# A change to a kernel

A Trainium2 kernel in Tile. Each change is traced through the code before it is run; then its result is given, and at the end why.

## The inputs

From the reference program:

~~~python
D_MODEL = 1024
BATCH = 1
SEQ = 512
DEPTH = 2
N_MIXERS = 2
RMS_EPS = 1e-6
ROPE_THETA = 10000.0
Q_BLOCK = 128
MAX_POS_OFFSET = 4096
DA_HEADS = 8
DA_QK_DIM = 64
DA_V_DIM = 2 * DA_QK_DIM
DA_WIDTH = DA_HEADS * DA_V_DIM
MLA_HEADS = 8
MLA_Q_LORA = 384
MLA_KV_LORA = 256
MLA_NOPE = 128
MLA_ROPE = 64
MLA_V = 128
MLA_WIDTH = MLA_HEADS * MLA_V
MLA_IN = MLA_Q_LORA + MLA_KV_LORA + MLA_ROPE + MLA_WIDTH
DEPTH_2 = 1
D_MIX = D_MODEL
HEAD_DIM = 64
D_ATTN = D_MIX // 2
N_HEADS = D_ATTN // HEAD_DIM
D_CONV = D_MIX - D_ATTN
D_IN = 3 * D_ATTN + 2 * D_CONV
CONV_WIDTH = 31
DILATED_BRANCHES = ((128, 1), (512, 4), (2048, 16))
ATTN_BLOCK = 128
N_GROUPS = 4
EXPERTS_PER_GROUP = 8
N_EXPERTS = N_GROUPS * EXPERTS_PER_GROUP
TOP_K_INNER = 2
D_EXPERT = D_MODEL // 2
MOE_BLOCK = 256
NORM_EPS = 1e-6
N_MOD = 6
_drawn_inputs = setup_inputs
def setup_inputs(seed=0):
    out = dict(first_inputs(seed))
    for name, value in second_inputs(seed + 1).items():
        if name != "x":
            out[name + "_2"] = value
    return out
def setup_inputs(seed=0):
    import zlib
    import numpy as np
    out = dict(_drawn_inputs(seed))
    spreads = {}
    factors = {'norm_g0': 4.371,
     'lam_q1': 4.156,
     'lam_k1': 5.876,
     'lam_q2': 8.0,
     'lam_k2': 8.0,
     'subln_g': 5.071,
     'ada_b1': 3.972,
     'norm_g1': 7.307,
     'q_a_norm_g': 8.0,
     'kv_a_norm_g': 6.588,
     'b_mod_2': 4.143,
     'g_norm1_2': 8.0,
     'conv_b_2': 8.0,
     'conv_ln_g_2': 8.0,
     'conv_ln_b_2': 8.0,
     'g_norm2_2': 4.768,
     'b_router_group_2': 5.712,
     'b_router_expert_2': 8.0}
    for name, (base, spread) in spreads.items():
        noise = np.random.default_rng([zlib.crc32(name.encode()), seed]).standard_normal(out[name].shape)
        drawn = base * np.exp(spread * noise) if base else spread * noise
        out[name] = __import__('jax').numpy.asarray(drawn.astype(out[name].dtype))
    for name, factor in factors.items():
        out[name] = (out[name] * factor).astype(out[name].dtype)
    return out
~~~

## The kernel

This version passes the check below. Parts that the changes do not touch are left out, as marked.

~~~python
import math
from contextlib import ExitStack
import numpy as np
import concourse.bass as bass
import concourse.tile as tile
from concourse import mybir
from concourse._compat import with_exitstack
from concourse.masks import make_identity
F32 = mybir.dt.float32
F32R = mybir.dt.float32r
I32 = mybir.dt.int32
AF = mybir.ActivationFunctionType
# ... lines 13 to 15 left out
P = 128
D = 1024
S = 512
KT = D // P
TT = S // P
# ... lines 21 to 33 left out
def packed_constants():
# ... lines 35 to 46 left out
    for j in range(2):
        for i in range(TT):
            k[:, K_AID + 4 * j + i] = j * S + i * P + np.arange(P) + 1
    half = 32
    inv = np.power(10000.0, -np.arange(half) / half).astype(np.float32)
    k[:, K_INV] = np.tile(inv, 4)
    for i in range(8):
        k[np.arange(P), K_DIAG + i * P + np.arange(P)] = -8.0 * 2.0 ** -(i + 1)
    return k
class Block:
    def __init__(self, ctx, tc, I, out):
        self.tc, self.nc, self.I, self.out = tc, tc.nc, I, out
        self.const = ctx.enter_context(tc.tile_pool(name="const", bufs=1))
        self.ps = ctx.enter_context(tc.tile_pool(name="ps", bufs=1, space=PSUM))
        self.dram = ctx.enter_context(tc.tile_pool(name="dram", bufs=1, space=bass.MemoryType.DRAM))
        self.later = []
# ... lines 63 to 69 stand in the diff
        self.win = [mybir.EngineType.Activation, mybir.EngineType.DVE]
    def bank(self, tag, bufs):
        return self.ps.tile([P, 512], F32, tag=tag, bufs=bufs, name="ps_" + tag)
    def mm(self):
        return self.bank("mm", 4)
    def sc(self):
        return self.bank("sc", 2)
    def tp(self):
        return self.bank("tp", 1)
    def pv(self):
        return self.bank("pv", 1)
    def ring(self):
        self.nring += 1
        more = self.wr2 is not None and self.nring % (self.nraw + 4) >= self.nraw
        pool, bufs = (self.wr2, 4) if more else (self.wr, self.nraw)
        return pool.tile([P, 1024], F32, tag="raw", name="raw", bufs=bufs)
    def load_raw(self, src):
        dims = list(src.shape[1:])
        raw = self.ring()
# ... lines 89 to 98 left out
    def split_w(self, raw, perm=None):
        nc = self.nc
        kt, n = raw.shape[1:]
        hi = self.wr.tile([P, 512], F32R, tag="hi", name="hi")[:, :kt * n].rearrange("p (k n) -> p k n", k=kt)
        lo = self.wr.tile([P, 512], F32R, tag="lo", name="lo")[:, :kt * n].rearrange("p (k n) -> p k n", k=kt)
        if perm is None:
            nc.scalar.copy(hi, raw)
            nc.gpsimd.tensor_tensor(lo, raw, hi, op=ALU.subtract)
        else:
            m, t, i = perm
            r = raw.rearrange("p k (m t i) -> p k m t i", m=m, t=t)
            for j in range(t):
                f = lambda x: x[:, :, j * m * i:(j + 1) * m * i].rearrange("p k (m i) -> p k m i", m=m)
                nc.scalar.copy(f(hi), r[:, :, :, j])
                nc.gpsimd.tensor_tensor(f(lo), r[:, :, :, j], f(hi), op=ALU.subtract)
        return hi, lo
    def weights(self, src, perm=None, seen=None):
        kt = src.shape[1]
        n = int(np.prod(src.shape[2:]))
        big, small = max(1, 1024 // n), max(1, 512 // n)
        for k0 in range(0, kt, big):
            kb = min(big, kt - k0)
            raw = self.load_raw(src[:, k0:k0 + kb])
            for k1 in range(0, kb, small):
# ... lines 123 to 125 left out
                hi, lo = self.split_w(raw[:, k1:k1 + kn, :], perm)
                yield k0 + k1, kn, hi, lo
    def proj_f(self, tiles, src, rhs, perm=None, seen=None):
        nc = self.nc
        kt = src.shape[1]
        w = int(np.prod(src.shape[2:])) // len(tiles)
        for k0, kn, hi, lo in self.weights(src, perm, seen):
            for i, t in enumerate(tiles):
                for k in range(kn):
                    rh, rl = rhs(k0 + k)
                    wh, wl = hi[:, k, i * w:(i + 1) * w], lo[:, k, i * w:(i + 1) * w]
                    first, last = k0 + k == 0, k0 + k == kt - 1
# ... lines 138 to 141 left out
    def scaled(self, pool, A):
        nc = self.nc
        hh = pool.tile([P, KT, S], F32R, tag="hh", name="xh")
        hl = pool.tile([P, KT, S], F32R, tag="hl", name="xl")
# ... lines 146 to 150 left out
    def proj_x(self, src, rhs, B):
# ... lines 152 to 160 left out
        self.drain(self.proj_f(t, src, rhs, seen=seen))
# ... lines 162 to 164 left out
    def proj_t(self, tiles, src, lhs):
        nc = self.nc
        kt = src.shape[1]
        for t in tiles:
            nc.tensor.matmul(t, self.zrow[:, 0:P], self.zrow, start=True, stop=True)
        for k0, kn, hi, lo in self.weights(src):
            for tt in range(TT):
                o = tiles[tt // 2][:, (tt % 2) * 256:(tt % 2) * 256 + 256]
                for k in range(kn):
                    xh, xl = lhs(k0 + k)
                    xh, xl = xh[:, tt * P:(tt + 1) * P], xl[:, tt * P:(tt + 1) * P]
                    wh, wl = hi[:, k, :], lo[:, k, :]
# ... lines 177 to 180 left out
    def acc_t(self, tiles, wts, kt, lhs):
        nc = self.nc
        for tt in range(TT):
            o = tiles[tt // 2][:, (tt % 2) * 256:(tt % 2) * 256 + 256]
            for k in range(kt):
                xh, xl = lhs(k)
                xh, xl = xh[:, tt * P:(tt + 1) * P], xl[:, tt * P:(tt + 1) * P]
                wh, wl = wts(k)
# ... lines 189 to 192 left out
    def split_x(self, hi, lo, src, lo_eng=None):
        nc = self.nc
        nc.scalar.copy(hi, src)
        (lo_eng or nc.vector).tensor_tensor(lo, src, hi, op=ALU.subtract)
    def split_p(self, hi, lo, src, parts=None):
# ... lines 198 to 202 left out
    def setup(self):
        nc, I, const = self.nc, self.I, self.const
        self.ident = const.tile([P, P], F32, name="ident")
# ... lines 206 to 214 left out
        self.silu = [const.tile([P, KT], F32, name=f"silu{i}") for i in range(2)]
        def columns(pool, names, dma, name):
            rows = []
            prow = pool.tile([P, P], F32, name=name)
            at = 0
# ... lines 220 to 321 left out
    def square(self, acc, t, scale=1.0, tag="acc0", bufs=1, add=None, sq=None):
# ... lines 323 to 330 left out
        (add or nc.vector).tensor_tensor(acc, acc, sq, op=ALU.add)
# ... lines 332 to 334 left out
        for i, acc in enumerate(accs):
# ... lines 336 to 341 left out
    def rstd(self, acc, n, eps=EPS, sums=None):
        V = self.nc.vector
# ... lines 344 to 354 left out
        for tt in range(TT):
# ... lines 356 to 359 left out
        V = self.nc.vector
# ... lines 361 to 366 left out
        for _ in range(3):
# ... lines 368 to 371 left out
    def make_h(self, pool, src, rstd, A, B):
        h, steps = self.h_steps(pool, src, rstd, A, B)
        self.drain(steps)
        return h
    def h_steps(self, pool, src, rstd, A, B):
        nc = self.nc
        hh = pool.tile([P, KT, S], F32R, tag="hh", name="hh")
        hl = pool.tile([P, KT, S], F32R, tag="hl", name="hl")
        def steps():
# ... lines 381 to 388 left out
    def rope(self, a, b, rows, pool, twice=False):
# ... lines 390 to 400 left out
        hl = pool.tile([P, 3, 1024], F32R, tag="rhl", name="rhl", bufs=1)
# ... lines 402 to 417 left out
        for kt in range(nk):
# ... lines 419 to 421 left out
    def residual(self, parts, src, gate, x, done=None, early=False, last=None):
        nc = self.nc
        def product(t, w, rhs, ks, start, stop):
            for f2 in range(2):
                for k in ks:
                    rh, rl = rhs(k)
                    wh, wl = (a[:, k, f2 * P:(f2 + 1) * P] for a in w)
                    nc.tensor.matmul(t[f2], wh, rh, start=start and k == ks[0], stop=False)
                    nc.tensor.matmul(t[f2], wh, rl, start=False, stop=False)
                    nc.tensor.matmul(t[f2], wl, rh, start=False, stop=stop and k == ks[-1])
# ... lines 432 to 445 left out
        for half in range(2):
# ... lines 447 to 471 left out
        I = self.I
# ... lines 473 to 480 left out
    def drain(*gens):
        for g in gens:
            for _ in g:
                pass
# ... lines 485 to 498 left out
        while name not in self.mods:
# ... lines 500 to 502 left out
        for _ in range(n):
# ... lines 504 to 512 left out
        for _ in steps:
# ... lines 514 to 527 left out
    def layer0(self):
        nc, tc, I = self.nc, self.tc, self.I
        w = I["w_in0"].rearrange("(k p) f -> p k f", p=P)
        with tc.tile_pool(name="da", bufs=1) as pl, tc.tile_pool(name="dar", bufs=2) as pr:
            units = [{} for _ in range(4)]
            h = self.first_unit(units[0], w, pl, pr)
            with tc.tile_pool(name="sp", bufs=1, side="right") as self.sp:
                self.drain(self.more)
# ... lines 536 to 545 left out
            A = self.affine(self.col["norm_g1"], self.mod("ada1")[:, 8:16], "A1")
# ... lines 547 to 552 left out
        self.acc = [None] if scale is None else [None, None]
# ... lines 554 to 567 left out
    def x_norm(self, out):
        self.drain(out)
# ... lines 570 to 574 left out
        self.rx = self.tmp.tile([P, 512], F32, tag="on", name="rx", bufs=1)
# ... lines 576 to 589 left out
    def da_rope(self, U, part, t, pr):
        hl = self.rope(t[0], t[1], P, pr, twice=(part == 1))
# ... lines 592 to 601 left out
    def first_unit(self, U, w, pl, pr):
        nc, I = self.nc, self.I
        V = nc.vector
        ada = self.const.tile([P, 16], F32, name="ada0")
        A = self.const.tile([P, KT], F32, name="A0")
# ... lines 607 to 609 left out
        h, steps = self.h_steps(pl, self.xT, self.rstd0, A, ada)
# ... lines 611 to 615 left out
        rows = {}
# ... lines 617 to 650 left out
        for j in range(4):
# ... lines 652 to 657 left out
            for part in range(2):
                hi, lo = self.split_w(rqk[:, :, 256 * part:256 * part + 256], (4, 2, 32))
                for i in range(2):
                    for k in range(2):
                        rh, rl = h(2 * j + k)
                        wh, wl = hi[:, k, i * P:(i + 1) * P], lo[:, k, i * P:(i + 1) * P]
                        t, first, last = qk[part][i], j + k == 0, 2 * j + k == KT - 1
# ... lines 665 to 667 left out
            hi, lo = self.split_w(rv[:, j % 2 * 2:j % 2 * 2 + 2, :])
            for tt in range(TT):
                o = vt[tt // 2][:, (tt % 2) * 256:(tt % 2) * 256 + 256]
                for k in range(2):
                    xh, xl = (x[:, tt * P:(tt + 1) * P] for x in h(2 * j + k))
                    wh, wl = hi[:, k, :], lo[:, k, :]
# ... lines 674 to 693 left out
        for kt in range(4):
# ... lines 695 to 698 left out
    def da_att(self, U, u, pl, pr):
# ... lines 700 to 732 left out
        def finish(i):
# ... lines 734 to 743 left out
            if qt == 3:
                o = out["o"]
                on = self.tmp.tile([P, 512], F32, tag="on", name="on", bufs=1)
                acc = self.square(None, o, tag="acc1")
                y = []
                def norm():
                    y.append(self.rstd(acc, 128, sums=sums[hd]))
                    self.drain(U["z"])
                    nc.vector.scalar_tensor_tensor(on, o, self.subg, U["zs"][:, hd, :], op0=ALU.mult, op1=ALU.mult)
                def gated():
                    nc.vector.tensor_tensor(on, on, self.rspread(y[0]), op=ALU.mult)
                    self.split_x(oh[:, hd, :], ol[:, hd, :], on)
# ... lines 756 to 764 left out
    def layer1(self):
        nc, tc, I = self.nc, self.tc, self.I
        w = I["w_in1"].rearrange("(k p) f -> p k f", p=P)
        self.phase = 1
        with tc.tile_pool(name="la", bufs=1) as pl:
# ... lines 770 to 775 left out
            rr = rope.enter_context(tc.tile_pool(name="lrope", bufs=2, side="right"))
            with tc.tile_pool(name="lraw", bufs=1) as pr:
                for name, c0, n, g in (("c", 384, 2, "kv_a_norm_g"), ("q", 0, 3, "q_a_norm_g")):
# ... lines 779 to 786 left out
                    for i in range(0, n if name == "q" else 0, 2):
                        m = min(2, n - i)
                        t = [self.mm() for _ in range(m)]
                        self.drain(self.proj_f(t, w[:, :, c0 + i * P:c0 + (i + m) * P], h))
# ... lines 791 to 794 left out
                    if name == "q":
                        t = self.mm()
                        self.drain(self.proj_f([t], w[:, :, 640:704], h))
# ... lines 798 to 809 left out
                    if name == "q":
# ... lines 811 to 813 left out
                        self.drain(units[0]["z"])
                    lat[name] = lambda k, lh=lh, ll=ll: (lh[:, k, :], ll[:, k, :])
            with ExitStack() as st:
                prs = [st.enter_context(tc.tile_pool(name="lar0", bufs=1))]
                for g in range(2):
                    a, b = self.mm(), self.mm()
                    self.drain(self.proj_f([a, b], wq[:, :, 4 * g:4 * g + 4, 128:192], lat["q"], perm=(4, 2, 32)))
                    hl = self.rope(a, b, P, rr)
                    for m in range(4):
                        self.move_q(qps[:, 4 * g + m, :], hl[32 * m:32 * m + 32])
                self.drain(self.la_proj(units[0], 0, lat, pl, prs[0]))
                self.pull_mods(2)
                rope.close()
                prs.append(st.enter_context(tc.tile_pool(name="lar1", bufs=1)))
# ... lines 828 to 838 left out
                self.drain(self.la_out(units[3], 3, self.x_done(None, self.col["final_norm_g"], prs[0])))
    def la_proj(self, U, hp, lat, pl, pr):
        nc, I = self.nc, self.I
# ... lines 842 to 870 left out
    def la_att(self, U, hp, kps, pl, pr):
# ... lines 872 to 898 left out
        def finish(i):
# ... lines 900 to 909 left out
            if qt == 3:
                self.drain(U["z"])
                on = self.tmp.tile([P, 512], F32, tag="on", name="on", bufs=1)
# ... lines 913 to 917 left out
    def block2(self):
        nc, tc, I = self.nc, self.tc, self.I
        w = I["w_in_2"][0].rearrange("(k p) f -> p k f", p=P)
        wo = I["w_out_2"][0]
        V = nc.vector
# ... lines 923 to 930 left out
        rx = self.tmp.tile([P, 512], F32, tag="on", name="rx", bufs=1)
        nc.scalar.copy(rx, self.rspread(y12))
        A = self.affine(self.col["g_norm1_2"], self.mod("mod0")[:, 8:16], "A2")
        V.tensor_tensor(A, A, g, op=ALU.mult)
        hp = self.hp
        with tc.tile_pool(name="dl", bufs=1) as pl, tc.tile_pool(name="dlr", bufs=2) as pr:
# ... lines 937 to 957 left out
            self.drain(self.conv_in(0, y, w, h, pl, pr))
            for c in (1, 2, 3):
                self.mix(self.conv_in(c, y, w, h, pl, pr), 2.6)
                self.drain(conv[c - 1])
# ... lines 962 to 975 left out
            self.drain(conv)
# ... lines 977 to 980 left out
            parts = [(0, lambda k: (oh[:, k, :], ol[:, k, :]))]
# ... lines 982 to 1003 left out
        for _ in att:
# ... lines 1005 to 1034 left out
        acc = self.mm()
# ... lines 1036 to 1044 left out
        acc = self.mm()
# ... lines 1046 to 1058 left out
        yh = pl.tile([P, 8, 512], F32R, tag="hh", name="yh")
        yl = pl.tile([P, 8, 512], F32R, tag="hl", name="yl")
# ... lines 1061 to 1065 left out
            th = self.tmp.tile([P, 512], F32, tag="on", name="th", bufs=1)
# ... lines 1067 to 1080 left out
    def dl_qk(self, U, j, w, h, pl, pr):
# ... lines 1082 to 1084 left out
        for part in range(2):
            t = self.mm()
            yield from self.proj_f([t], w[:, :, part * 512 + j * P:part * 512 + j * P + P], h)
            hl = pr.tile([P, 3, 512], F32R, tag="dhl", name="dhl")
# ... lines 1089 to 1098 left out
    def dl_att(self, U, j, o_parts, pr, dist, cnt, diag):
# ... lines 1100 to 1125 left out
        def finish(i):
# ... lines 1127 to 1135 left out
            self.transpose_p(pp.pop(i), nk, ph[:, :nk, qc], pq[:, :nk, qc])
            if qt % 2:
                for kt in range(nk):
                    q0 = P if kt == qt else 0
                    oc = o[:, qt // 2 * 256 + q0:qt // 2 * 256 + 256]
                    a, b = vh[:, kt, :], vl[:, kt, :]
                    nc.tensor.matmul(oc, a, ph[:, kt, q0:], start=(kt == 0), stop=False)
                    nc.tensor.matmul(oc, a, pq[:, kt, q0:], start=False, stop=False)
                    nc.tensor.matmul(oc, b, ph[:, kt, q0:], start=False, stop=(kt == qt))
            if qt == 3:
                r = slice(64 * m, 64 * m + 64)
                self.split_x(oh[r], ol[r], o[r, :])
        yield from self.pipeline(8, score, soft, finish)
    def router_weights(self, pl):
        nc, I, const = self.nc, self.I, self.const
        self.A3 = self.affine(self.col["g_norm2_2"], self.mod("mod2")[:, 0:8], "A3")
        wr = pl.tile([P, 2, KT, 36], F32, name="wrt")
# ... lines 1153 to 1158 left out
        col = lambda c: c.unsqueeze(2).broadcast_to([P, KT, 36])
        nc.vector.tensor_tensor(wb, w, col(self.mod("mod1")[:, 8:16]), op=ALU.mult)
        nc.vector.tensor_tensor(w, w, col(self.A3), op=ALU.mult)
        t = self.tp()
        for k in range(KT):
            nc.tensor.matmul(t[:, 0:36], self.ones[1], wb[:, k, :], start=(k == 0), stop=(k == KT - 1))
        nc.vector.tensor_tensor(self.lb, self.lb, t[:, 0:36], op=ALU.add)
        self.lw = w
    def logits(self, k):
        nc = self.nc
        if k == 0:
            self.lg = self.sc()
            nc.tensor.matmul(self.lg, self.zrow[:, 0:P], self.zrow, start=True, stop=True)
        for tt in range(TT):
            nc.tensor.matmul(self.lg[:, tt * 36:tt * 36 + 36], self.xT[:, k, tt * P:(tt + 1) * P], self.lw[:, k, :],
                             start=False, stop=(k == KT - 1), skip_group_check=True)
    def route(self, pl, rp):
        nc, const = self.nc, self.const
        V = nc.vector
# ... lines 1178 to 1192 stand in the diff
            n[0] += 1
            return pool.tile(shape, F32, name=f"r{n[0]}")
        def bc(a, shape):
            return a.broadcast_to(shape)
        T3 = [P, TT, 32]
        L = new([P, TT, 36], pl)
        V.tensor_tensor(L, self.lg[:, :TT * 36].rearrange("p (t f) -> p t f", t=TT), bc(y.unsqueeze(2), [P, TT, 36]),
                        op=ALU.mult)
        V.tensor_tensor(L, L, bc(self.lb.unsqueeze(1), [P, TT, 36]), op=ALU.add)
        G, E = L[:, :, 0:4], L[:, :, 4:36]
        def first_max(src, w, oh):
            m, b, eq = new([P, TT], pl), new([P, TT], pl), new([P, TT, w])
# ... lines 1205 to 1211 left out
        gm, _ = first_max(G, 4, og)
        off = new([P, TT, 4])
        V.tensor_scalar(off, og, 1.0, HUGE, op0=ALU.subtract, op1=ALU.mult)
# ... lines 1215 to 1231 left out
        pp = self.sc()
# ... lines 1233 to 1238 left out
        V.reduce_sum(rk, t4, axis=AX.X)
        V.tensor_scalar(rb, rk, 63.5, 1.0 / 128.0, op0=ALU.subtract, op1=ALU.mult)
        V.tensor_scalar(rb, rb, MAGIC, None, op0=ALU.add)
        V.tensor_scalar(rb, rb, MAGIC, None, op0=ALU.subtract)
# ... lines 1243 to 1258 left out
    def slots_of(self, rp, bc, K, R):
        nc, V = self.nc, self.nc.vector
        G, gm, m, b, oh, C, ls, rk = (R[x] for x in ("G", "gm", "m", "b", "oh", "C", "ls", "rk"))
        n = [0]
        def new(shape):
            n[0] += 1
            return rp.tile(shape, F32, name=f"s{n[0]}")
# ... lines 1266 to 1269 left out
        V.tensor_tensor(gd, G, bc(gm.unsqueeze(2), [P, TT, 4]), op=ALU.subtract)
        nc.scalar.activation(gd, gd, AF.Exp)
        V.reduce_sum(pg, gd, axis=AX.X)
        V.reciprocal(pg, pg)
        e2 = new([P, TT])
        V.tensor_tensor(e2, m[1], m[0], op=ALU.subtract)
        nc.scalar.activation(e2, e2, AF.Exp)
        r = new([P, TT])
        V.tensor_scalar(r, e2, 1.0, None, op0=ALU.add)
# ... lines 1279 to 1315 left out
        V.tensor_tensor(b7, i7, bc(end.unsqueeze(1), [1, 7, 32]), op=ALU.is_lt)
        V.tensor_tensor(a7, a7, b7, op=ALU.mult)
# ... lines 1318 to 1320 left out
        V.tensor_scalar(b7, i7, 128.0, 128.0, op0=ALU.mult, op1=ALU.add)
        V.tensor_tensor(b7, b7, bc(s32.unsqueeze(1), [1, 7, 32]), op=ALU.add)
        V.tensor_tensor(b7, b7, a7, op=ALU.mult)
# ... lines 1324 to 1338 left out
        pos, ov, an, sl, blk = (new([P, 2, TT]) for _ in range(5))
        V.tensor_tensor(pos, rk, st, op=ALU.subtract)
        tiles_over(ov, pos, [P, 2, TT])
        V.scalar_tensor_tensor(sl, ov, -128.0, pos, op0=ALU.mult, op1=ALU.add)
        V.tensor_scalar(an, ov, 0.0, None, op0=ALU.is_gt)
        V.tensor_tensor(bs, bs, ov, op=ALU.add)
        V.tensor_tensor(bs, bs, eid, op=ALU.subtract)
        V.scalar_tensor_tensor(bs, bs, 31.0, an, op0=ALU.add, op1=ALU.mult)
        V.tensor_tensor(blk, eid, bs, op=ALU.add)
        tb = self.sc()
        for j in range(2):
            os_ = rp.tile([P, TT, P], F32, tag="os", name="os", bufs=1)
            V.tensor_tensor(os_, bc(K(K_IOTA, 128).unsqueeze(1), [P, TT, P]), bc(sl[:, j, :].unsqueeze(2), [P, TT, P]),
                            op=ALU.is_equal)
            obk = rp.tile([P, TT, 40], F32, tag="obk", name="obk", bufs=1)
            V.tensor_tensor(obk, bc(K(K_IOTA, 40).unsqueeze(1), [P, TT, 40]),
                            bc(blk[:, j, :].unsqueeze(2), [P, TT, 40]), op=ALU.is_equal)
            vals = rp.tile([P, TT, 2, 40], F32, tag="vals", name="vals", bufs=1)
# ... lines 1357 to 1361 left out
        V.tensor_copy(self.slot_w, tb[:, 40:80])
        em_ = new([P, 40])
        V.tensor_scalar(em_, tb[:, 0:40], 0.0, 65536.0, op0=ALU.is_equal, op1=ALU.mult)
        V.scalar_tensor_tensor(self.slots, tb[:, 0:40], -1.0, em_, op0=ALU.add, op1=ALU.add)
    def h2_rows(self, y):
        nc = self.nc
        rp = self.right.enter_context(self.tc.tile_pool(name="rt0", bufs=1, side="right"))
        dg = rp.tile([P, KT, P], F32, name="dga")
        for k in range(KT):
            nc.scalar.activation(dg[:, k, :], self.ident, AF.Copy, scale=self.A3[:, k:k + 1])
        brow = rp.tile([P, D], F32, name="brow")
        self.row(brow, self.mod("mod1")[:, 8:16])
        for tt in range(TT):
            ht = rp.tile([P, D], F32, tag="htok", name="htok", bufs=4)
            for f in range(2):
                t = self.mm()
                for k in range(4):
                    nc.tensor.matmul(t[:, k * P:(k + 1) * P], self.xT[:, 4 * f + k, tt * P:(tt + 1) * P],
                                     dg[:, 4 * f + k, :], start=True, stop=True)
                fs = slice(f * 512, f * 512 + 512)
                if f and tt < 2:
                    nc.vector.scalar_tensor_tensor(ht[:, fs], t, y[:, tt:tt + 1], brow[:, fs], op0=ALU.mult, op1=ALU.add)
                else:
# ... lines 1385 to 1398 stand in the diff
        plan = [(0, c) for c in ("g0", "u0", "g1", "u1")]
        for e in range(32):
            nxt = [] if e == 31 else [(e + 1, c) for c in ("g0", "u0", "g1", "u1")]
            if e == 30:
                plan += nxt + [(e, "d0"), (e, "d1")]
            else:
                plan += nxt[0:2] + [(e, "d0")] + nxt[2:3] + [(e, "d1")] + nxt[3:4]
        with tc.tile_pool(name="moe", bufs=1) as pl, ExitStack() as st:
            self.mraw = [st.enter_context(tc.tile_pool(name="mraw", bufs=1))]
            self.loaded, self.split = {}, {}
            def stream():
                for e, c in plan:
                    self.loaded[e, c] = self.load_m(I[names[c[0]]][0, e], c)
                    yield
            self.loads = stream()
            next(out)
            for _ in range(self.npre):
                next(self.loads)
            self.drain(out)
# ... lines 1418 to 1423 left out
            self.gt2 = pl.tile([P, D], F32, name="gt2")
            self.mhl = st.enter_context(tc.tile_pool(name="mhl", bufs=self.nmhl))
            with tc.tile_pool(name="rt", bufs=1) as rp:
                rest = self.route(pl, rp)
                self.split = {(0, "g0"): list(self.halves(0, "g0"))}
                for _ in range(self.nmraw[0] - self.npre):
                    next(self.loads)
                self.right.close()
            pr = st.enter_context(tc.tile_pool(name="moeh", bufs=1, side="right"))
            hs = pr.tile([P, KT, 2 * S + P], F32, name="hs", bufs=1)
            self.mraw.append(st.enter_context(tc.tile_pool(name="mraw2", bufs=1)))
            with tc.tile_pool(name="moer", bufs=2) as pr:
                self.mr, self.late = pr, {}
                rows = self.sort_rows(hs, pl, pr)
                next(rows)
                nc.gpsimd.memset(hs[:, :, 2 * S:], 0.0)
                cur = self.gate_up(0, hs[:, :, 0:P], pr)
                with tc.tile_pool(name="rl", bufs=1, side="right") as rp:
                    rest(rp)
                for _ in cur[0]:
# ... lines 1444 to 1477 stand in the diff
        raw = self.raw_tile(self.nload % sum(self.nmraw) >= self.nmraw[0])
# ... lines 1479 to 1485 stand in the diff
        hi = self.mhl.tile([P, 1024], F32R, tag="hi", name="mhi")
        lo = self.mhl.tile([P, 1024], F32R, tag="lo", name="mlo")
        hi = hi.rearrange("p (k n) -> p k n", k=raw.shape[1])
        lo = lo.rearrange("p (k n) -> p k n", k=raw.shape[1])
        nc.scalar.copy(hi, raw)
        nc.vector.tensor_tensor(lo, raw, hi, op=ALU.subtract)
        return hi, lo
    def chunk(self, e, c):
        while (e, c) not in self.loaded:
            next(self.loads)
        return self.loaded.pop((e, c))
    def sort_rows(self, hs, pl, pr):
        nc = self.nc
        def gather(b, gx):
            nc.gpsimd.indirect_dma_start(out=gx, out_offset=None, in_=self.h2d[:, :],
                                         in_offset=bass.IndirectOffsetOnAxis(ap=self.order[:, b:b + 1], axis=0),
                                         bounds_check=S - 1, oob_is_err=False)
        def turn(b, gx):
# ... lines 1504 to 1511 stand in the diff
        gx = {}
        def get(b):
            if b < 2 or b > 5:
                gx[b] = pl.tile([P, D], F32, tag="y", name="gx", bufs=2)
            elif b < 4:
                gx[b] = raw[:, b % 2 * D:b % 2 * D + D]
            else:
                g = pr.tile([P, KT, P], F32R, tag=("gh", "gl")[b % 2], name="gx")
                gx[b] = g.rearrange("p k s -> p (k s)").bitcast(F32)
            gather(b, gx[b])
        raw = self.raw_tile(1)
        for b in range(6):
            get(b)
        for b in range(8):
            turn(b, gx.pop(b))
            if b < 2:
                get(b + 6)
            yield
    def halves(self, e, c):
        if (e, c) in self.split:
            yield from self.split.pop((e, c))
        elif e == "v":
# ... lines 1534 to 1542 stand in the diff
            k = raw.shape[1] // 2
            for half in range(2):
                yield self.split_m(raw[:, k * half:k * half + k, :])
    def gate_up(self, e, win, pr):
        nc = self.nc
        gh = pr.tile([P, KT, P], F32R, tag="gh", name="gh")
        gl = pr.tile([P, KT, P], F32R, tag="gl", name="gl")
        self.split_x(gh, gl, win)
        acc = [self.mm(), self.mm()]
        def steps():
            for c in ("g0", "u0", "g1", "u1"):
                a = acc[c[0] == "u"]
                for half, (hi, lo) in enumerate(self.halves(e, c)):
                    for k in range(2):
                        kt = 4 * int(c[1]) + 2 * half + k
                        nc.tensor.matmul(a, gh[:, kt, :], hi[:, k, :], start=(kt == 0), stop=False)
                        nc.tensor.matmul(a, gl[:, kt, :], hi[:, k, :], start=False, stop=False)
                        nc.tensor.matmul(a, gh[:, kt, :], lo[:, k, :], start=False, stop=(kt == KT - 1))
                    yield
        return steps(), acc
    def hidden(self, acc, sw, pr):
        hid = pr.tile([P, 512], F32, tag="hid", name="hid", bufs=1)
        self.nc.scalar.activation(hid, acc[0], AF.Silu)
        self.nc.vector.scalar_tensor_tensor(hid, hid, sw, acc[1], op0=ALU.mult, op1=ALU.mult)
        return hid
    def hidden_t(self, hid, pr, tags=("hdh", "hdl"), n=4):
# ... lines 1569 to 1575 stand in the diff
    def down(self, e, h, slot, pr):
        nc = self.nc
        hh, hl = h
        acc = [self.sc(), self.sc()]
        for c in ("d0", "d1"):
            for k, (hi, lo) in enumerate(self.halves(e, c)):
                kt = 2 * int(c[1]) + k
                for f in range(2):
                    wh, wl = hi[:, 0, f * 512:f * 512 + 512], lo[:, 0, f * 512:f * 512 + 512]
                    nc.tensor.matmul(acc[f], hh[:, kt, :], wh, start=(kt == 0), stop=False)
# ... lines 1586 to 1591 stand in the diff
            if e == 31:
                self.add_sums(0)
            yh, yl = (self.mr.tile([P, KT, P], F32R, tag=t, name=t).rearrange("p k s -> p (k s)") for t in ("gh", "gl"))
            for f, fs in enumerate(halves):
                nc.vector.tensor_tensor(y[:, fs], acc[f], self.gt2[:, fs], op=ALU.mult)
                self.split_x(yh[:, fs], yl[:, fs], y[:, fs])
            self.late[e] = yh, yl
            if e == 31:
                self.add_sums(1)
# ... lines 1601 to 1607 stand in the diff
    def row(self, dst, col):
        nc = self.nc
        for half in range(2):
            t = self.mm()
            for k in range(4):
                c = 4 * half + k
                nc.tensor.matmul(t[:, k * P:(k + 1) * P], col[:, c:c + 1].broadcast_to([P, P]), self.ident,
                                 start=True, stop=True)
            nc.scalar.copy(dst[:, half * 512:half * 512 + 512], t)
    def overflow(self, hs, pl, pr):
        nc, tc, I = self.nc, self.tc, self.I
        cur = pl.tile([P, 2, 8], F32, name="ovcur")
        nc.vector.tensor_copy(cur[:, 0, :], self.slots[:, 32:40])
        nc.vector.tensor_copy(cur[:, 1, :], self.slot_w[:, 32:40])
        own = pl.tile([1, 2, 8], I32, name="ovown")
        nc.vector.tensor_copy(own[:, 0, :], self.ov_e)
        nc.vector.tensor_copy(own[:, 1, :], self.starts[:, 32:40])
        nxt = pl.tile([P, 2, 8], F32, name="ovnxt")
        nown = pl.tile([1, 2, 8], I32, name="ovnown")
        it = pl.tile([P, 1], I32, name="ovit")
        total = nc.values_load(self.ov_e[0:1, 7:8], min_val=0, max_val=7)
        with tc.For_i(0, total, 1):
            e = nc.sync.value_load(own[0:1, 0, 0:1], min_val=0, max_val=31)
            r = nc.values_load(own[0:1, 1, 0:1], engines=self.win, min_val=0, max_val=2 * S)
            nc.vector.tensor_copy(it, cur[:, 0, 0:1])
            self.ov_w = {n: I[w][0, bass.ds(e, 1)][0] for n, w in
                         (("g", "w_exp_gate_2"), ("u", "w_exp_up_2"), ("d", "w_exp_down_2"))}
            steps, acc = self.gate_up("v", hs[:, :, bass.ds(r, P)], pr)
            self.drain(steps)
            hh = self.hidden_t(self.hidden(acc, cur[:, 1, 0:1], pr), pr)
            self.drain(self.down("v", hh, it, pl))
            nc.vector.tensor_copy(nxt[:, :, 0:7], cur[:, :, 1:8])
            nc.vector.tensor_copy(cur[:, :, 0:7], nxt[:, :, 0:7])
# ... lines 1641 to 1656 stand in the diff
    def final(self, pl):
        nc = self.nc
        V = nc.vector
        halves = [slice(f * 512, f * 512 + 512) for f in range(2)]
        ss = pl.tile([P, TT, 2], F32, name="fss")
        banks = [self.mm, self.mm, self.mm, self.mm, self.tp, self.pv, self.sc, self.sc]
        total = []
# ... lines 1664 to 1670 stand in the diff
                for i, y in enumerate(self.late[e]):
                    nc.tensor.matmul(total[2 * tt + f], self.to_tok[e][:, tt, :], y[:, fs], start=False,
                                     stop=(e == LATE[-1] and i == 1))
        def squares(tt):
            for f, fs in enumerate(halves):
                nc.scalar.activation(self.ys[tt][:, 1, fs], total[2 * tt + f], AF.Square, accum_out=ss[:, tt, f:f + 1])
        def finish(t0):
            v = pl.tile([P, 2], F32, name=f"fv{t0}")
            V.tensor_tensor(v, ss[:, t0:t0 + 2, 0], ss[:, t0:t0 + 2, 1], op=ALU.add)
            V.tensor_scalar(v, v, 1.0 / D, EPS, op0=ALU.mult, op1=ALU.add)
            r = self.rsqrt(v, 2, f"f{t0}", pl)
            for tt in (t0, t0 + 1):
                for f, fs in enumerate(halves):
                    o = self.ys[tt][:, 0, fs]
                    V.scalar_tensor_tensor(o, total[2 * tt + f], r[:, tt - t0:tt - t0 + 1], self.gfin[:, fs],
                                           op0=ALU.mult, op1=ALU.mult)
                    nc.sync.dma_start(self.out[0, tt * P:(tt + 1) * P, fs], o)
        begin(0)
        rows(0, LATE[0])
        rows(0, LATE[1])
# ... lines 1691 to 1693 left out
        rows(1, LATE[0])
        rows(1, LATE[1])
        squares(1)
        begin(2)
        rows(2, LATE[0])
        rows(2, LATE[1])
# ... lines 1700 to 1703 left out
        rows(3, LATE[0])
        rows(3, LATE[1])
        squares(3)
        finish(2)
    def token_map(self, pl):
        nc, V = self.nc, self.nc.vector
        self.to_tok = {}
        z = pl.tile([P, D], F32, tag="y", name="zero", bufs=2)
# ... lines 1712 to 1725 left out
    def run(self):
        tc = self.tc
        self.right = ExitStack()
        with self.right, tc.tile_pool(name="tiny", bufs=4) as self.tiny:
            xp = self.right.enter_context(tc.tile_pool(name="xt", bufs=1, side="right"))
            self.tmp = self.right.enter_context(tc.tile_pool(name="tmp", bufs=2, side="right"))
            self.xT = xp.tile([P, KT, S], F32, name="xT")
            self.md = self.right.enter_context(tc.tile_pool(name="md", bufs=1, side="right"))
            with ExitStack() as self.right2:
                self.experts(self.dense())
    def start(self):
        nc, I = self.nc, self.I
# ... lines 1738 to 1740 left out
        for tt in range(TT):
# ... lines 1742 to 1748 left out
        for tt in range(TT):
            for f in range(2):
                fs = slice(f * 512, f * 512 + 512)
# ... lines 1752 to 1761 left out
        self.rstd0 = self.tmp.tile([P, 512], F32, tag="on", name="rstd0", bufs=1)
        nc.vector.tensor_copy(self.rstd0, r)
    def dense(self):
# ... lines 1765 to 1767 left out
        with tc.tile_pool(name="rope", bufs=1) as self.rp, tc.tile_pool(name="wr", bufs=3) as self.wr:
            with tc.tile_pool(name="wr2", bufs=1) as self.wr2:
                with tc.tile_pool(name="sp", bufs=1, side="right") as self.sp:
# ... lines 1771 to 1789 left out
    arrays, I = {}, {}
# ... lines 1791 to 1793 left out
        I[name] = nc.dram_tensor(f"in_{name}_dram", a.shape, mybir.dt.from_np(a.dtype), kind="ExternalInput").ap()
# ... lines 1795 to 1802 left out
~~~

## The check

Each version is built for the chip and then run in the instruction-level simulator with its race detector on. The run must end, and the outputs must be finite and agree with the reference within bounds. A version can fail by a data race, a semaphore race, a deadlock, NaN or inf, wrong values, a read of memory that it has not written, or a refusal by the build. The simulator fills memory that was never written with NaN and refuses most reads of bytes that still belong to an earlier tile. Tile gives a tile its slot at its first write; tiles of one tag take their slots in the order in which the code first writes them, while other ready work may be reordered; a deadlock over slots is found when the kernel is built. The race detector takes semaphore waits and drains, with what follows from them, as order. Queue order serves between TensorE's matmuls and transposes, except in the row-tile case below; on another engine it does not order a compute instruction's write after an earlier compute instruction's read, whatever the distance. It also counts as data races, when nothing orders them, two engines on one PSUM bank and 32-partition quadrant, reads included; two matmuls from different row tiles of one tiling mode into one bank and quadrant; and two Pool instructions in which different Q7 cores both read or both write the same 16 partitions, the cores being counted from each operand's start partition. A wait on an engine's compute instruction covers its earlier compute instructions. Most reads of SBUF or PSUM bytes last written under another tensor's name are refused, padding included.

## Change 1, to the kernel above

~~~diff
--- before.py
+++ after.py
@@ -63,7 +63,7 @@
         self.phase = 0
         self.wr2, self.nring = None, 0
         self.mods = {}
-        self.nmraw, self.npre, self.nmhl, self.nload = (8, 1), 7, 3, 0
+        self.nmraw, self.npre, self.nmhl, self.nload = (8, 1), 7, 4, 0
         self.p0, self.m0, self.r0 = (4.0, 5.0, 4.8, 1.2), (1.3, 0.7, 0.9, 0.31), (0.35, 0.25, 0.2, 0.0)
         self.p1, self.m1, self.r1 = (2.8, 3.2, 5.8, 2.2), (0.9, 1.2, 1.3, 0.8), (0.35, 0.4, 0.35, 0.02)
         self.p2, self.m2 = (3.2, 1.8, 1.6, 0.0), (1.0, 1.1)
@@ -1178,15 +1178,15 @@
         K = lambda a, n: self.kc[:, a - K_TRI:a - K_TRI + n]
         self.h2d = self.dram.tile([S, D], F32, name="h2d")
         self.yd = self.dram.tile([2 * S, D], F32, name="yd")
-        self.xtok = pl.tile([P, TT, D], F32, name="xtok")
+        self.xd = self.dram.tile([S, D], F32, name="xd")
         self.order = const.tile([P, 8], I32, name="order")
         self.starts = const.tile([1, 40], I32, name="starts")
         self.slots = const.tile([P, 40], I32, name="slots")
         self.slot_w = const.tile([P, 40], F32, name="slotw")
         self.ov_e = const.tile([1, 8], I32, name="ove")
         y = self.y3
-        self.h2_rows(y)
-        self.x_rows()
+        rp0 = self.h2_rows(y)
+        self.x_rows(rp0)
         self.row(self.gt2, self.mod("mod2")[:, 8:16])
         n = [0]
         def new(shape, pool=rp):
@@ -1385,14 +1385,17 @@
                     nc.scalar.activation(ht[:, fs], t, AF.Copy, scale=y[:, tt:tt + 1])
                     nc.gpsimd.tensor_tensor(ht[:, fs], ht[:, fs], brow[:, fs], op=ALU.add)
             nc.sync.dma_start(self.h2d[tt * P:(tt + 1) * P, :], ht)
-    def x_rows(self):
+        return rp
+    def x_rows(self, rp):
         nc = self.nc
         for tt in range(TT):
+            xt = rp.tile([P, D], F32, tag="htok", name="xtok", bufs=4)
             for half in range(2):
                 t = self.mm()
                 for k in range(4):
                     nc.tensor.transpose(t[:, k * P:(k + 1) * P], self.xT[:, 4 * half + k, tt * P:(tt + 1) * P], self.ident)
-                nc.scalar.copy(self.xtok[:, tt, half * 512:half * 512 + 512], t)
+                nc.scalar.copy(xt[:, half * 512:half * 512 + 512], t)
+            nc.sync.dma_start(self.xd[tt * P:(tt + 1) * P, :], xt)
     def experts(self, out):
         nc, tc, I = self.nc, self.tc, self.I
         names = {"g": "w_exp_gate_2", "u": "w_exp_up_2", "d": "w_exp_down_2"}
@@ -1444,34 +1447,119 @@
                     next(rows, None)
                 self.drain(rows)
                 self.token_map(pl)
-                for e in range(32):
-                    if e == 6:
-                        for _ in range(3):
-                            next(self.loads)
-                        self.overflow(hs, pl, pr)
-                    if e == 31:
-                        self.drain(self.loads)
-                        self.load_sums()
-                    hid = self.hidden(cur[1], self.slot_w[:, e:e + 1], pr) if e < 31 else None
-                    nxt = None
-                    if e < 31:
-                        r = nc.values_load(self.starts[0:1, e + 1:e + 2], engines=self.win, min_val=0, max_val=2 * S)
-                        nxt = self.gate_up(e + 1, hs[:, :, bass.ds(r, P)], pr)
-                    more = iter(nxt[0] if nxt else ())
-                    next(more, None)
-                    next(more, None)
-                    hh = self.hidden_t(hid, pr) if e < 31 else last
-                    next(more, None)
-                    next(more, None)
-                    if e == 30:
-                        self.drain(more)
-                        last = self.hidden_t(self.hidden(nxt[1], self.slot_w[:, 31:32], pr), pr, ("gh", "gl"), KT)
-                    for _ in self.down(e, hh, self.slots[:, e:e + 1], pl):
-                        next(more, None)
-                    self.drain(more)
-                    cur = nxt
+                self.stream_experts(cur[1], hs, pl, pr)
                 self.final(pl)
             st.close()
+    def pin(self):
+        bb = self.nc.cur_bb
+        if self.pinned[0] is not bb:
+            self.pinned = [bb, len(bb.bb.instructions), {}]
+            return
+        _, at, last = self.pinned
+        traced = bb.bb.instructions
+        for ins in traced[at:]:
+            if ins.engine in (mybir.EngineType.PE, mybir.EngineType.Activation, mybir.EngineType.DVE):
+                if ins.engine in last:
+                    self.tc.add_manual_dep(ins, last[ins.engine].name, mybir.DependencyInfo(
+                        mybir.DependencyClass.NoSync, mybir.DependencyReason.DATA), reason="program order")
+                last[ins.engine] = ins
+        self.pinned[1] = len(traced)
+    def stream_experts(self, acc, hs, pl, pr):
+        nc = self.nc
+        self.pinned = [None, 0, {}]
+        rows, accs, hid, hdt, dacc = {}, {0: acc}, {}, {}, {}
+        chunks = {"g": ("g0", "u0", "g1", "u1"), "d": ("d0", "d1")}
+        def window(e):
+            r = nc.values_load(self.starts[0:1, e:e + 1], engines=self.win, min_val=0, max_val=2 * S)
+            gh = pr.tile([P, KT, P], F32R, tag="gh", name="gh")
+            gl = pr.tile([P, KT, P], F32R, tag="gl", name="gl")
+            self.split_x(gh, gl, hs[:, :, bass.ds(r, P)])
+            rows[e] = gh, gl
+        def silu(e):
+            hid[e] = pr.tile([P, 512], F32, tag="hid", name="hid", bufs=1)
+            nc.scalar.activation(hid[e], accs[e][0], AF.Silu)
+        def gated(e):
+            if e not in hid:
+                silu(e)
+            nc.vector.scalar_tensor_tensor(hid[e], hid[e], self.slot_w[:, e:e + 1], accs.pop(e)[1], op0=ALU.mult,
+                                           op1=ALU.mult)
+        def turn(e):
+            t = hdt[e] = self.tp()
+            for k in range(4):
+                nc.tensor.transpose(t[:, k * P:(k + 1) * P], hid[e].rearrange("t (p k) -> t k p", k=4)[:, k, :],
+                                    self.ident)
+        def parts(e):
+            tags, n = (("gh", "gl"), KT) if e == 31 else (("hdh", "hdl"), 4)
+            hh, hl = (pr.tile([P, n, P], F32R, tag=t, name=t, bufs=2 if n == KT else 1)[:, 0:4, :] for t in tags)
+            self.split_x(hh, hl, hdt[e].rearrange("p (k s) -> p k s", k=4))
+            hdt[e] = hh, hl
+        def step(kind, e, j):
+            def mms(hi, lo):
+                if kind == "g":
+                    if j == 0:
+                        accs[e] = [self.mm(), self.mm()]
+                    gh, gl = rows[e]
+                    a = accs[e][chunks["g"][j // 2][0] == "u"]
+                    for k in range(2):
+                        kt = 4 * (j // 4) + 2 * (j % 2) + k
+                        nc.tensor.matmul(a, gh[:, kt, :], hi[:, k, :], start=(kt == 0), stop=False)
+                        nc.tensor.matmul(a, gl[:, kt, :], hi[:, k, :], start=False, stop=False)
+                        nc.tensor.matmul(a, gh[:, kt, :], lo[:, k, :], start=False, stop=(kt == KT - 1))
+                else:
+                    if j == 0:
+                        dacc[e] = [self.sc(), self.sc()]
+                    hh, hl = hdt[e]
+                    for f in range(2):
+                        wh, wl = hi[:, 0, f * 512:f * 512 + 512], lo[:, 0, f * 512:f * 512 + 512]
+                        nc.tensor.matmul(dacc[e][f], hh[:, j, :], wh, start=(j == 0), stop=False)
+                        nc.tensor.matmul(dacc[e][f], hl[:, j, :], wh, start=False, stop=False)
+                        nc.tensor.matmul(dacc[e][f], hh[:, j, :], wl, start=False, stop=(j == 3))
+            return (e, chunks[kind][j // 2], j % 2), mms
+        def run(prog):
+            steps = [x[0] for x in prog if not callable(x)]
+            made, taken, at = [], {}, 0
+            for x in prog:
+                if callable(x):
+                    x()
+                else:
+                    while at < len(steps) and at < steps.index(x[0]) + self.nmhl:
+                        e, c, half = steps[at]
+                        if half == 0:
+                            taken[e, c] = self.chunk(e, c)
+                        raw = taken.pop((e, c)) if half else taken[e, c]
+                        k = raw.shape[1] // 2
+                        made.append(self.split_m(raw[:, k * half:k * half + k, :]))
+                        del raw
+                        at += 1
+                        self.pin()
+                    x[1](*made.pop(0))
+                self.pin()
+        def period(e):
+            g = lambda j: step("g", e + 1, j)
+            d = lambda j: step("d", e, j)
+            prog = [lambda: gated(e), g(0), g(1), lambda: turn(e), g(2), lambda: parts(e), g(3)]
+            if e < 30:
+                prog += [d(0), g(4), lambda: window(e + 2), d(1), g(5), lambda: e == 5 or silu(e + 1), d(2), g(6), d(3),
+                         lambda: self.product(e, dacc.pop(e), pl), g(7)]
+                return prog
+            f = lambda j: step("d", 31, j)
+            return prog + [g(4), g(5), lambda: silu(31), g(6), g(7), self.load_sums, d(0), lambda: gated(31), d(1), lambda: turn(31), d(2),
+                           lambda: parts(31), d(3), f(0), self.load_x, lambda: self.product(30, dacc.pop(30), pl), f(1), f(2), f(3),
+                           lambda: self.product(31, dacc.pop(31), pl)]
+        window(1)
+        prog = []
+        for e in range(6):
+            prog += period(e)
+        run(prog)
+        for _ in range(3):
+            next(self.loads)
+        self.overflow(hs, pl, pr)
+        self.pinned = [None, 0, {}]
+        prog = []
+        for e in range(6, 30):
+            prog += period(e)
+        prog += period(30)
+        run(prog)
     def raw_tile(self, i):
         return self.mraw[i].tile([P, 2048], F32, tag="raw", name="mraw", bufs=self.nmraw[i])
     def load_m(self, w, c):
@@ -1479,7 +1567,7 @@
         self.nload += 1
         k, i = (2, int(c[1])) if c[0] == "d" else (4, int(c[1]))
         raw = raw.rearrange("p (k n) -> p k n", k=k)
-        self.nc.sync.dma_start(raw, w[i * k * P:(i + 1) * k * P, :].rearrange("(k p) f -> p k f", p=P))
+        self.nc.sync.dma_start(raw, w.rearrange("(p k) f -> p k f", p=P)[:, i * k:(i + 1) * k, :])
         return raw
     def split_m(self, raw):
         nc = self.nc
@@ -1504,8 +1592,8 @@
             for half in range(2):
                 t = self.tp() if half else self.pv()
                 for k in range(4):
-                    nc.tensor.transpose(t[:, k * P:(k + 1) * P], gx[:, (4 * half + k) * P:(4 * half + k + 1) * P],
-                                        self.ident)
+                    nc.tensor.transpose(t[:, k * P:(k + 1) * P],
+                                        gx.rearrange("t (p k) -> t k p", k=KT)[:, 4 * half + k, :], self.ident)
                 dst = hs[:, 4 * half:4 * half + 4, b * P:(b + 1) * P]
                 tv = t.rearrange("p (k s) -> p k s", k=4)
                 (nc.scalar.copy if half else nc.vector.tensor_copy)(dst, tv)
@@ -1534,9 +1622,9 @@
             for half in range(2):
                 raw = self.mhl.tile([P, 1024], F32R, tag="hi", name="vraw").bitcast(F32)
                 k = 1 if c[0] == "d" else 2
-                r = (2 * int(c[1]) + half) * k * P
+                r = (2 * int(c[1]) + half) * k
                 raw = raw.rearrange("p (k n) -> p k n", k=k)
-                self.nc.sync.dma_start(raw, self.ov_w[c[0]][r:r + k * P, :].rearrange("(k p) f -> p k f", p=P))
+                self.nc.sync.dma_start(raw, self.ov_w[c[0]].rearrange("(p k) f -> p k f", p=P)[:, r:r + k, :])
                 yield self.split_m(raw)
         else:
             raw = self.chunk(e, c)
@@ -1569,7 +1657,7 @@
         nc = self.nc
         t = self.tp()
         for k in range(4):
-            nc.tensor.transpose(t[:, k * P:(k + 1) * P], hid[:, k * P:(k + 1) * P], self.ident)
+            nc.tensor.transpose(t[:, k * P:(k + 1) * P], hid.rearrange("t (p k) -> t k p", k=4)[:, k, :], self.ident)
         hh, hl = (pr.tile([P, n, P], F32R, tag=t, name=t, bufs=2 if n == KT else 1)[:, 0:4, :] for t in tags)
         self.split_x(hh, hl, t.rearrange("p (k s) -> p k s", k=4))
         return hh, hl
@@ -1586,6 +1674,9 @@
                     nc.tensor.matmul(acc[f], hl[:, kt, :], wh, start=False, stop=False)
                     nc.tensor.matmul(acc[f], hh[:, kt, :], wl, start=False, stop=(kt == 3))
                 yield
+        self.product(e, acc, pr, slot)
+    def product(self, e, acc, pr, slot=None):
+        nc = self.nc
         y = pr.tile([P, D], F32, tag="y", name="y", bufs=2)
         halves = [slice(f * 512, f * 512 + 512) for f in range(2)]
         if e in LATE:
@@ -1601,7 +1692,7 @@
             return
         for f, fs in enumerate(halves):
             nc.scalar.copy(y[:, fs], acc[f])
-        self.scatter(slot, y)
+        self.scatter(self.slots[:, e:e + 1] if slot is None else slot, y)
     def scatter(self, slot, y):
         self.nc.gpsimd.indirect_dma_start(out=self.yd[:, :], out_offset=bass.IndirectOffsetOnAxis(ap=slot, axis=0),
                                           in_=y, in_offset=None, bounds_check=2 * S - 1, oob_is_err=False)
@@ -1641,16 +1732,23 @@
             nc.vector.tensor_copy(nown[:, :, 0:7], own[:, :, 1:8])
             nc.vector.tensor_copy(own[:, :, 0:7], nown[:, :, 0:7])
     def load_sums(self):
+        self.drain(self.loads)
         self.ys = []
         for tt in range(TT):
             y = self.raw_tile(0).rearrange("p (j f) -> p j f", j=2)
             for j in range(2):
                 self.nc.sync.dma_start(y[:, j], self.yd[j * S + tt * P:j * S + (tt + 1) * P, :])
             self.ys.append(y)
+    def load_x(self):
+        self.xtok = []
+        for t in (0, 2):
+            x = self.raw_tile(0).rearrange("p (j f) -> p j f", j=2)
+            self.nc.sync.dma_start(x, self.xd[t * P:(t + 2) * P, :].rearrange("(j p) f -> p j f", p=P))
+            self.xtok += [x[:, 0], x[:, 1]]
         self.gfin = self.raw_tile(0)[:, 0:D]
         self.nc.sync.dma_start(self.gfin, self.I["g_final_2"].unsqueeze(0).broadcast_to([P, D]))
     def add_sums(self, tt):
-        V, y, x = self.nc.vector, self.ys[tt], self.xtok[:, tt, :]
+        V, y, x = self.nc.vector, self.ys[tt], self.xtok[tt]
         V.tensor_tensor(y[:, 0], y[:, 0], y[:, 1], op=ALU.add)
         V.tensor_tensor(y[:, 0], y[:, 0], self.gt2, op=ALU.mult)
         V.tensor_tensor(x, x, y[:, 0], op=ALU.add)
@@ -1664,7 +1762,7 @@
         def begin(tt):
             for fs in halves:
                 t = banks.pop(0)()
-                nc.tensor.matmul(t, self.ident, self.xtok[:, tt, fs], start=True, stop=False)
+                nc.tensor.matmul(t, self.ident, self.xtok[tt][:, fs], start=True, stop=False)
                 total.append(t)
         def rows(tt, e):
             for f, fs in enumerate(halves):
~~~

### Trace

1. The hunks, in order.
- `nmhl` 3 to 4: tags `hi`/`lo` in `mhl`.
- `route`: `self.xtok` in `pl` goes, DRAM tile `xd` comes, `x_rows` takes pool `rt0`.
- `h2_rows` returns `rp`; `x_rows` writes tag `htok` and DMAs to `xd`.
- The expert loop becomes `stream_experts`, with `pin` chaining PE, Activation and DVE. It touches tags `gh`/`gl`, `hid`, `hdh`/`hdl`, `hi`/`lo`, `raw`, and banks mm 4, sc 2, tp 1.
- `load_m`, `turn`, `halves` and `hidden_t` change "(k p)" to "(p k)".
- `down` is split off into `product`.
- `load_x`, `add_sums` and `begin` take `xtok` as a list of raw tiles.

2. Space. `xtok` held 4*1024*4 = 16 KiB per partition. A fourth `hi` and `lo` add 4 + 4 = 8 KiB. The total falls by 8 KiB while both pools stand, and `xt` shares the four `htok` slots of 4 KiB. No growth.

3. Does `xd` hold all rows before it is read? `x_rows` fills both 512 halves of `xt` for tt 0..3 and stores rows tt*128 to tt*128+127. `load_x` reads rows 0..255, then 256..511, as "(j p) f -> p j f", so `x[:, 0]` is block t and `x[:, 1]` is t+1. The list has four entries in block order. Tile tracks the DRAM tile as it does `h2d`. `rt0` lives until `self.right.close()`, after `route`. The values match the old `xtok`.

4. Do the permutations agree? Gate weights: 1024 rows viewed as p*8+k; chunk i takes k 4i..4i+3, half takes two. `hs` block c now holds `gx` columns p*8+c. Kt is 4*(j//4)+2*(j%2)+k: j=0 gives 0,1; j=3 gives 2,3 on u; j=7 gives 6,7. Down weights: 512 rows as p*4+k, chunk i takes 2i..2i+1, and `hid` block k takes columns p*4+k. In `halves` for "v", gate r = 2*(2c+half), down r = 2c+half; both match kt. Expert 0 passes through the same `load_m` and `turn`. The strided transpose inputs step 32 or 16 bytes along the free dimension, and dim 0 stays the partition, which is legal.

5. Does consumption follow the plan? Period e < 30 asks for g0, u0, d0, g1, d1, u1, which is `nxt[0:2]`, d0, g1, d1, u1. Period 30 asks for g0, u0, g1, u1, d0, d1, then 31's d0, d1, as the plan has at e = 30 and 31. After period 5, 4 + 36 = 40 chunks are consumed; three more loads fit raw slots. No chunk is skipped and no `StopIteration` arises.

6. `hi`/`lo` slots. At step i the loop makes splits up to i+3, so four are live in four slots. Split i+3 reuses the slot of i-1, whose matmuls were traced earlier. Pinned ACT and DVE therefore never wait on a later PE instruction. At period 0 expert 0's gate steps are exhausted by `for _ in cur[0]`. The overflow begins with `made` empty, so its `vraw`, hi and lo have slots.

7. `gh`/`gl`, two slots. `window(e+2)` stands after `g(4)` of period e; rows[e] finished in period e-1, and rows[e+1] keeps the other slot. Before the overflow rows[7] is live and rows[6] is spent, so the loop's tile fits. At the end: `parts(31)` takes rows[30]'s slot, yh of 30 takes rows[31]'s after `g(7)`, and yh of 31 takes that of `hdt[31]` after `f(3)`. All of those readers are traced earlier.

8. Banks. `gated(e)` frees accs[e] while accs[e+1] takes the other mm pair. `silu(e+1)` follows `g(5)`, where the g accumulator reaches kt = 7; u lies in another bank, so bank and quadrant are distinct. `e == 5 or silu` leaves the single `hid` slot free for the overflow, and `gated(6)` runs the missing Silu.

9. The suspicious place: in period 30 `f(0)` allocates two sc banks before `product(30, ...)` is traced, and sc has two. Can PE and DVE wait in a ring? `f(0)` waits for the release of dacc[30], hence for product(30)'s DVE reads. Those DVE reads follow, by pin, the split for `f(3)`, whose slot needs only `d(3)`'s matmuls, traced before `f(0)`. Product(30) also needs yh/yl slots, freed by `g(7)`, and a `y` slot, freed by an earlier scatter. Its ACT copies follow that same split. Nothing in product(30) hangs on `f(0)`, so the scheduler can place it first although it is traced later. No cycle. PSUM accumulation is kept too, since dacc[30] closed with `stop` at `d(3)`.

10. tp and `hdh`: `turn(31)` comes after `parts(30)` read the bank; for e up to 30, `parts(e)` follows `d(3)` of e-1. Single slots hold.

11. Raw slots at the end. `load_sums` drains (31,d0) and (31,d1), then takes four tiles, `load_x` two and `gfin` one: seven held in pool 0's eight. (30,d0/d1) and (31,d0/d1) are all split before `f(0)`'s matmuls, so the slots free without the sums. The sums read `yd` after `product(29)`'s scatter; 30 and 31 take the `LATE` path. `add_sums(0)` runs in `product(31)`, after `load_x`.

12. `pin` edges. The new instruction names the previous one of its engine, always backwards in trace, so the edges add no loop by themselves. NoSync edges only order; Tile's own semaphores still cover the data. The block object is reset to None after the overflow, whose loop body calls no `pin`. Whether `cur_bb` keeps its identity between calls would affect only how much is pinned.

13. `product` from `down`: called with "v" and slot `it`, it is outside `LATE`, copies on ACT and scatters on that slot. `None` picks `self.slots[:, e:e+1]`. `y` stays in `pl` in both callers. Left-out lines in `final` and `token_map` are not judged.

14. Weighing: no fault on the printed lines. The riskiest access is the write of dacc[31] into sc banks still held by dacc[30]. It is closed by `lambda: self.product(30, dacc.pop(30), pl)` depending on nothing from `f(0)`. A pass is forecast, with remaining risk in the pinned schedule and in unprinted lines.

Verdict before the run: it passes the check (chance of passing: 77 in 100).

### Result

The version passed the check. It also gave the right result on a Trainium2 chip.

## Why change 1 passed

A near version deadlocked:

~~~text
DeadlockException: Deadlock detected!
Tile hid_11156 (needed by I-11021, BassTileLoopBlock from kernel.py::1721) is waiting for a slot of tag 'hid' (without tag= or offset=, a tile's tag is its name) of pool 'moer' (bufs=1); all of that tag's slots are held by hid_10956.
Tile mraw_11437 (needed by I-11438, InstDMACopy from kernel.py::1571) is waiting for a slot of tag 'raw' of pool 'mraw' (bufs=8); all of that tag's slots are held by mraw_10992, mraw_10994, mraw_10996, mraw_11268, mraw_11333, mraw_11367, mraw_11395, mraw_11420.
[cut]
~~~

From that version to this one (the hunks that bear on the fault; 4 others are left out):

~~~diff
--- before.py
+++ after.py
@@ -1539,12 +1540,11 @@
             prog = [lambda: gated(e), g(0), g(1), lambda: turn(e), g(2), lambda: parts(e), g(3)]
             if e < 30:
-                prog += [d(0), g(4), lambda: window(e + 2), d(1), g(5), lambda: silu(e + 1), d(2), g(6), d(3),
+                prog += [d(0), g(4), lambda: window(e + 2), d(1), g(5), lambda: e == 5 or silu(e + 1), d(2), g(6), d(3),
                          lambda: self.product(e, dacc.pop(e), pl), g(7)]
                 return prog
             f = lambda j: step("d", 31, j)
-            return prog + [g(4), g(5), lambda: silu(31), g(6), g(7), d(0), lambda: gated(31), d(1), lambda: turn(31), d(2),
-                           lambda: parts(31), d(3), f(0), lambda: self.product(30, dacc.pop(30), pl), f(1), f(2), f(3),
+            return prog + [g(4), g(5), lambda: silu(31), g(6), g(7), self.load_sums, d(0), lambda: gated(31), d(1), lambda: turn(31), d(2),
+                           lambda: parts(31), d(3), f(0), self.load_x, lambda: self.product(30, dacc.pop(30), pl), f(1), f(2), f(3),
                            lambda: self.product(31, dacc.pop(31), pl)]
-        self.taken = {}
         window(1)
         prog = []
~~~

The easiest place to break was the single `hid` slot across the `For_i` loop of `overflow`. `silu(e + 1)` writes `hid[e+1]` a period early, and its last reader is `turn(e+1)` in the next period. The loop body also takes a tile of tag `hid` with `bufs=1`, through `hidden`. The near version ran `silu(e + 1)` in period 5 too, so `hid[6]` would be released only by `turn(6)`, traced after the loop, while the loop needed the slot first. The message shows this: the `BassTileLoopBlock` needs `hid_11156` and `hid_10956` holds the only slot. The message prints only the tag and id, but tiles of one tag are first written in code order, and the last `hid` tile written before the loop is `hid[6]`, so `hid_10956` is `hid[6]`.

The line `lambda: e == 5 or silu(e + 1)` leaves `hid` empty at the loop. `gated(6)` supplies the value afterwards through `if e not in hid:`.

The second wait, `mraw_11437` on eight full `raw` slots, is likely work queued behind the blocked loop; the cut message does not establish a separate cycle. The diff also puts `load_sums` and `load_x` into the list of period 30; where they stood before is not printed, and no run isolates that.

The deciding rule, one slot and a holder whose last reader cannot run before the requester, comes from the code and the message. Being traced later is not enough by itself: `product(30, ...)` is traced after `f(0)`, which needs its banks, and that passed.

The trace in hindsight. The forecast was right. Step 8 decided it: it names `e == 5 or silu` and says it keeps the single `hid` slot free for the overflow, with `gated(6)` making up the Silu. The sums agree: 4 + 36 = 40 chunks by the end of period 5, splits up to i+3 in four slots, 4 + 2 + 1 = 7 raw tiles at the end. Step 11's claim that 30 and 31 are in `LATE` leans on a left-out line. The result settles step 9's doubt: `f(0)`, traced before `product(30, ...)` with both `sc` banks held, caused no deadlock. It also settles that step 12's pin edges close no cycle.

To carry over. When software pipelining moves a tile's first write earlier, check each block between that write and its last reader, above all a loop, for a request on the same tag, and count that tag's `bufs`.
